# A change to a kernel

A Trainium2 kernel in raw Bass. Each change is traced through the code before it is run; then its result is given, and at the end why.

## The inputs

From the reference program:

~~~python
D_MODEL = 1024
BATCH = 1
SEQ = 512
DEPTH = 1
D_MIX = D_MODEL
NSA_HEADS = 8
NSA_KV_GROUPS = 2
NSA_HEAD_DIM = 64
NSA_HPG = NSA_HEADS // NSA_KV_GROUPS
CMP_BLOCK = 32
CMP_STRIDE = 16
CMP_HIDDEN = 256
SLC_BLOCK = 64
SLC_TOPK = 8
WINDOW = 512
FORCE_SCORE = 1e4
GLA_HEADS = 4
GLA_DK = 64
GLA_DV = 128
GLA_GATE_RANK = 16
GLA_TAU = 16.0
GLA_CHUNK = 64
ROPE_THETA = 500000.0
ROT_DIM = NSA_HEAD_DIM // 4
D_FF = 2816
CONV_W = 3
EPS = 1e-6
Q_BLOCK = 64
NEG = -1e30
NSA_Q_W = NSA_HEADS * NSA_HEAD_DIM
NSA_KV_W = NSA_KV_GROUPS * NSA_HEAD_DIM
GLA_QK_W = GLA_HEADS * GLA_DK
GLA_V_W = GLA_HEADS * GLA_DV
IN_SPLITS = [NSA_Q_W, 6 * NSA_KV_W, 3 * NSA_HEADS, GLA_QK_W, GLA_QK_W, GLA_V_W, GLA_GATE_RANK, GLA_V_W]
D_IN = sum(IN_SPLITS)
CHUNK = 64
N_META = 16
DN_HEADS = 8
DN_DK = 128
DN_DV = 256
DN_CONV = 4
DN_QK = DN_HEADS * DN_DK
DN_V = DN_HEADS * DN_DV
SB_HEADS = 8
SB_DH = 128
SB_W = SB_HEADS * SB_DH
SB_BLOCK = 128
D_FF_2 = -(-8 * D_MODEL // (3 * 256)) * 256
def setup_inputs(seed=0):
    out = dict(first_inputs(seed))
    for name, value in second_inputs(seed + 1).items():
        if name != "x":
            out[name + "_2"] = value
    return out
def setup_inputs(seed=0):
    import zlib
    import numpy as np
    out = dict(_drawn_inputs(seed))
    spreads = {}
    factors = {'nsa_q_norm': 8.0,
     'nsa_k_norm': 8.0,
     'cmp_pos_k': 8.0,
     'conv_b': 3.583,
     'norm_mix_gain_2': 5.141,
     'dn_out_norm_gain_2': 8.0,
     'sb_q_norm_gain_2': 27.957,
     'sb_k_norm_gain_2': 26.829,
     'norm_ffn_gain_2': 14.685}
    for name, (base, spread) in spreads.items():
        noise = np.random.default_rng([zlib.crc32(name.encode()), seed]).standard_normal(out[name].shape)
        drawn = base * np.exp(spread * noise) if base else spread * noise
        out[name] = __import__('jax').numpy.asarray(drawn.astype(out[name].dtype))
    for name, factor in factors.items():
        out[name] = (out[name] * factor).astype(out[name].dtype)
    return out
~~~

## The kernel

This version passes the check below. Parts that the changes do not touch are left out, as marked.

~~~python
from contextlib import ExitStack
import numpy as np
import concourse.bass as bass
from concourse import mybir
F32 = mybir.dt.float32
F32R = mybir.dt.float32r
ACT = mybir.ActivationFunctionType
ALU = mybir.AluOpType
AX = mybir.AxisListType
ds = bass.ds
P = 128
SEQ = 512
D = 1024
KT = D // P
TT = SEQ // P
META = 16
T2 = SEQ + META
HALF = T2 // 2
# ... lines 19 to 124 left out
def chunks_cols(w, c0, n, rows=slice(0, D)):
    a = w[rows, c0:c0 + n * P].reshape(KT, P, n, P)
    return a.transpose(2, 1, 0, 3).reshape(n, P, 1024)
def chunks_rows512(w, c0, groups=1):
# ... lines 129 to 197 left out
def chunk_product(K, pe, s, bank, x_hi, x_lo, ranges, indent=0):
# ... lines 199 to 209 left out
    K.cleared = K.live
    K.stage += 1
    K.live = [K.nc.alloc_semaphore(f"{n}_{K.stage}") for n in names]
    return K.live
def named_sems(K, *names):
    return dict(zip(names, sems(K, *names)))
def cst(K, name, rows=P):
    a, n = CONST_COLS[name]
    a1 = CONST_COLS["of block 1"][0]
    return K.const1[0:rows, a - a1:a - a1 + n] if a >= a1 else K.const[0:rows, a:a + n]
def par(K, name, rows=P):
# ... lines 221 to 249 left out
def residual_hi(K, act, z, d, gain, ready):
# ... lines 251 to 254 left out
    act.activation(K.sq[:, d % 2], K.h[:, d], ACT.Square).then_inc(z["squares"], 1)
# ... lines 256 to 259 left out
def residual_acc(K, dve, z, d):
# ... lines 261 to 263 left out
    dve.tensor_tensor(K.acc[:], K.sq[:, 0] if d == 1 else K.acc[:], K.sq[:, d % 2], ALU.add).then_inc(z["acc"], 1)
# ... lines 265 to 457 left out
TILES = (3, 0, 1, 2)
# ... lines 459 to 462 left out
def first_mixers(K, R, v):
# ... lines 464 to 499 left out
    with ExitStack() as c:
# ... lines 501 to 508 left out
        gates = scratch(K, c, "gates", [P, TT * 24])
# ... lines 510 to 516 left out
        with K.nc.Block() as block:
# ... lines 518 to 560 left out
            def _(pe):
                ident, tri = cst(K, "ident"), cst(K, "tri_incl")
# ... lines 563 to 578 left out
                def decayed_keys():
                    pe.wait_ge(z["k_decayed"], 1)
                    for f in range(2):
                        for t in range(TT):
                            tr = pe.transpose(K.ps[:, 4 + t // 2, 256 * (t % 2) + f * P:256 * (t % 2) + (f + 1) * P],
                                              ekd[:, f, t * P:(t + 1) * P], ident)
                    tr.then_inc(z["k_decayed_t"], 1)
# ... lines 586 to 619 left out
                def gate_rows():
                    pe.wait_ge(z["masked_t"], 4)
                    pe.wait_ge(z["cols_free"], 8)
                    for t in range(TT):
                        tr = pe.transpose(K.ps[:, 4, 24 * t:24 * t + 24], cols[0:24, 2, t * P:(t + 1) * P], cst(K, "ident", 24)[:, 0:24])
                    tr.then_inc(z["gates_t"], 1)
# ... lines 626 to 634 left out
                def k_transposes(b):
# ... lines 636 to 640 left out
                    for g in range(NSA_G):
                        for t in range(TT):
                            kb = ks[:, t, b, 64 * g:64 * g + 64]
                            pe.transpose(K.ps[0:64, 6 + g, t * P:(t + 1) * P], kb, ident)
                            tr = pe.matmul(K.ps[64:128, 6 + g, t * P:(t + 1) * P], kb, ident, start=True, stop=True, skip_group_check=True)
                        tr.then_inc(z["k_t"], 1)
                def gelu_transposes():
                    pe.wait_ge(z["gelu"], 1)
                    pe.wait_ge(z["gates_free"], 1)
                    for f in range(2):
                        tr = pe.transpose(K.ps[:, 4, f * P:(f + 1) * P], gl[:, f * P:(f + 1) * P], ident)
                    tr.then_inc(z["gelu_t"], 1)
# ... lines 653 to 666 left out
                def q_transposes(j):
# ... lines 668 to 672 left out
                    for i in range(4):
                        tr = pe.transpose(K.ps[:, 4 + j % 2, i * P:(i + 1) * P], q[:, TILES[j], i * P:(i + 1) * P], ident)
                    tr.then_inc(z["q_t"], 1)
# ... lines 676 to 684 left out
                def c_transposes(j):
                    pe.wait_ge(z["c_weights"], j + 1)
                    for i in range(4):
                        tr = pe.transpose(K.ps[:, c_bank(j), i * P:(i + 1) * P],
                                          sc[:, j, 2 * i:2 * i + 2].rearrange("p h n -> p (h n)"), ident)
                    tr.then_inc(z["c_t"], 1)
# ... lines 691 to 789 left out
                def scores(w):
                    if w >= N_STEPS:
                        return
                    (t, i), b = UNITS[w // 2], w % 2
                    ext, j = (t + 1) * P, 2 * b + i // 2
                    if w >= 2:
                        pe.wait_ge(z["probs"], w - 1)
                    for a in range(2):
                        pe.matmul(K.ps[:, 2 * b + a, 0:ext], R.qT[64 * a:64 * a + 64, i, t * P:(t + 1) * P],
                                  R.kT[64 * a:64 * a + 64, j, 0:ext], start=True, stop=False, skip_group_check=True)
                    for a in range(2):
                        mm = pe.matmul(K.ps[:, 2 * b + a, t * P:ext], ident_r[:], causal_r[:], start=False, stop=True, skip_group_check=True)
                    mm.then_inc(z["scores"], 1)
                def transposed(w):
                    t, i = UNITS[w // 2]
                    for a in range(2):
# ... lines 806 to 808 left out
                        for kt in range(t + 1):
                            tr = pe.transpose(K.ps[:, 4 + a, kt * P:(kt + 1) * P], pr[:, w % 3, a, kt * P:(kt + 1) * P], ident)
                        tr.then_inc(z[f"transposed_{a}"], 1)
                def values(w):
# ... lines 813 to 827 left out
                    mm.then_inc(z["pv"], 1)
# ... lines 829 to 846 left out
                for t in range(TT):
                    pe.wait_ge(z["o_gated"], t + 1)
                    for hh in range(GLA_H):
                        tr = pe.transpose(K.ps[:, t, hh * P:(hh + 1) * P], o[:, t, hh * P:(hh + 1) * P], ident)
                    tr.then_inc(z["o_t"], 1)
                values(N_STEPS - 1)
            @block.scalar
            def _(act):
                ch = K.act_chain
                act.wait_ge(z["gains_in"], 16)
                for k in range(KT):
# ... lines 858 to 865 left out
                    act.activation(K.sq[:, k % 2], K.h[:, k], ACT.Square).then_inc(z["squares"], 1)
# ... lines 867 to 886 left out
                def k_out(i):
                    act.wait_ge(z["k_t"], i + 1)
                    act.activation(R.kT[:, i], K.ps[:, 6 + i % 2, :], ACT.Copy).then_inc(z["k_free"], 1)
# ... lines 890 to 900 left out
                for c_ in range(N_IN):
# ... lines 902 to 925 left out
                    elif c_ == 7:
# ... lines 927 to 931 left out
                        act.activation(causal_r[:], cst(K, "causal"), ACT.Copy).then_inc(z["mask_made"], 1)
# ... lines 933 to 944 left out
                    elif c_ == 12:
# ... lines 946 to 948 left out
                        act.activation(gates[:], K.ps[:, 4, 0:96], ACT.Sigmoid).then_inc(z["gates_free"], 1)
# ... lines 950 to 1014 left out
                def pv_hi(w):
                    t, i = UNITS[w // 2]
                    if w % 2 == 1 and i == 3:
                        act.wait_ge(z["pv"], w + 1)
# ... lines 1019 to 1042 left out
            def _(dve):
# ... lines 1044 to 1256 left out
                def maximum(w):
                    if w < N_STEPS:
                        dve.wait_ge(z["scores"], w + 1)
# ... lines 1260 to 1262 left out
                def weights(w):
                    if w >= N_STEPS:
                        return
                    (t, i), b = UNITS[w // 2], w % 2
                    dve.wait_ge(z["probs"], w + 1)
                    ch.link(dve, dve.reciprocal(fc[:, w % 4], sm[:, w % 4]))
                    ch.link(dve, dve.tensor_tensor(fc[:, w % 4], fc[:, w % 4], gates4[:, t, 2 * i:2 * i + 2, 1 + b], ALU.mult))
                    p = pr[:, w % 3, 0, 0:(t + 1) * P]
                    dve.tensor_scalar(p, p, fc[:, w % 4, 0:1], None, ALU.mult).then_inc(z["weights_0"], 1)
# ... lines 1272 to 1299 left out
            def _(pool):
# ... lines 1301 to 1316 left out
                def weights(w):
                    t = UNITS[w // 2][0]
                    p = pr[:, w % 3, 1, 0:(t + 1) * P]
                    pool.wait_ge(z["weights_0"], w + 1)
                    pool.tensor_tensor(p, p, fc[:, w % 4, 1:2].to_broadcast([P, (t + 1) * P]), ALU.mult).then_inc(z["weights_1"], 1)
# ... lines 1322 to 1339 left out
def block1(K, v):
    with ExitStack() as c:
        R = Core()
        R.rows, R.cols = scratch(K, c, "rows", [P, 4 * 2048]), scratch(K, c, "cols", [P, 8 * 512])
        R.qT, R.kT = scratch(K, c, "qT", [P, 4, SEQ]), scratch(K, c, "kT", [P, 4, SEQ])
        K.const1 = scratch(K, c, "const_1", [P, v["const"].shape[1] - K.const.shape[1]])
# ... lines 1346 to 1357 left out
A_K = A_V + 4096
# ... lines 1359 to 1361 left out
M_DZ, M_BUF = 0, 8 * T2
A_SBK, A_SBV = A_V, A_V + 8 * T2
def mixed(K, at, *dims, rows=slice(0, P)):
    n = int(np.prod(dims))
    return shaped(K.mx_f[rows, at:at + n], dims)
GATE_BY = "p (g m j) -> p g m j"
class DeltaOutput:
    SEMS = ("o_squares", "o_mean", "o_root", "o_factor", "o_normed", "o_t", "o_silu", "o_gated", "o_hi", "o_lo")
    ORDER = [(j, f, p) for j in range(2) for f in range(2) for p in range(2)]
    def __init__(self, K, S, z):
        self.K, self.S, self.z = K, S, z
        self.dz = mixed(K, M_DZ, KT, SEQ)
        self.squares, self.ss, self.y = region(K, A_K, 16, DN_V), region(K, A_END, 48), region(K, A_ST, 2, SEQ)
    def act(self, act, step):
        K, z, ss = self.K, self.z, self.ss
# ... lines 1377 to 1398 left out
        K, z, ss = self.K, self.z, self.ss
# ... lines 1400 to 1425 left out
    def pe(self, pe, step):
        K, z = self.K, self.z
# ... lines 1428 to 1431 left out
        for f in range(2):
            if j:
                pe.wait_ge(z["o_gated"], 2 * f + 2)
            for m in range(8):
                tr = pe.transpose(K.ps[:, 4 + 2 * f + m // 4, P * (m % 4):P * (m % 4) + P], self.S.v[:, m, j, f * P:(f + 1) * P],
                                  cst(K, "ident"))
            tr.then_inc(z["o_t"], 1)
class HeadNorms:
    SEMS = ("n_squares", "n_sums", "n_factor", "n_spread", "n_normed")
    def __init__(self, K, z, sq, rt, heads, eps, scales, gains):
        self.K, self.z, self.sq, self.rt, self.heads, self.eps, self.scales, self.gains = K, z, sq, rt, heads, eps, scales, gains
    def square(self, act, i):
# ... lines 1444 to 1446 left out
        act.activation(self.sq[:, i % 4], self.heads[i], ACT.Square).then_inc(self.z["n_squares"], 1)
    def sums(self, pe, b):
# ... lines 1449 to 1451 left out
        for h, (a, e) in enumerate(FULL):
            for c in range(4):
                mm = pe.matmul(self.K.ps[32 * c:32 * c + 32, 4 + h, 0:HALF], cst(self.K, "pick"), self.sq[:, c, a:e],
                               start=True, stop=True)
        mm.then_inc(self.z["n_sums"], 1)
    def factor(self, act, b):
        K, rt = self.K, self.rt.rearrange("p (a b) -> p a b", a=2)
# ... lines 1459 to 1461 left out
        K.act_chain.link(act, act.activation(rt, K.ps[:, 4:6, 0:HALF], ACT.Ln, bias=self.eps))
        act.activation(rt, rt, ACT.Exp, scale=-0.5, bias=float(np.log(self.scales[b]))).then_inc(self.z["n_factor"], 1)
    def spread(self, pe, b, pair):
# ... lines 1465 to 1467 left out
        for h, (a, e) in enumerate(FULL):
            for c in (2 * pair, 2 * pair + 1):
                mm = pe.matmul(self.K.ps[:, 4 + 2 * (c % 2) + h, 0:HALF], cst(self.K, "first_row")[32 * c:32 * c + 32],
                               self.rt[32 * c:32 * c + 32, a:e], start=True, stop=True)
        mm.then_inc(self.z["n_spread"], 1)
    def scale(self, dve, b, pair):
        K = self.K
        dve.wait_ge(self.z["n_spread"], 2 * b + pair + 1)
        for c in range(2):
            i = 4 * b + 2 * pair + c
            x2 = self.heads[i].rearrange("p (a b) -> p a b", a=2)
            f, gain = K.ps[:, 4 + 2 * c:6 + 2 * c, 0:HALF], self.gains[b]
# ... lines 1480 to 1483 left out
class DeltaRows:
    SEMS = ("r_rows", "r_act", "r_dve")
    def __init__(self, K, S, z, vT, v_meta_t, grp):
        self.K, self.S, self.z, self.vT, self.v_meta_t, self.grp = K, S, z, vT, v_meta_t, grp
        self.hm = slice(32 + HG * grp, 32 + HG * grp + HG)
        self.done, self.bank_of, self.n_act, self.n_dve = 0, {}, 0, 0
    def unit_pe(self, pe, unit, bank):
        K, S, (kind, i, j) = self.K, self.S, unit
        out, ident = K.ps[:, bank], cst(K, "ident")
        for q in range(4):
            part = out[:, q * P:q * P + P]
            if kind == "k_meta":
                mm = pe.transpose(part[0:META], S.qk[:, HG + q, 0:META], ident)
            elif kind == "v_meta":
                mm = pe.transpose(part[0:META], self.v_meta_t[:, 4 * j + q], ident)
            elif kind == "v":
                mm = pe.transpose(part, self.vT[:, j, q % 2, 2 * i + q // 2].rearrange("p b n -> p (b n)"), ident)
            else:
                a = META + CH * (2 * i + q // 2)
                for p in range(2):
                    mm = pe.matmul(part[CH * p:CH * p + CH], S.qk[:, HG + 2 * (q % 2) + p, a:a + CH], ident, start=True, stop=True)
        mm.then_inc(self.z["r_rows"], 1)
    def unit_act(self, act, unit, bank, count):
        K, S, (kind, i, j) = self.K, self.S, unit
# ... lines 1508 to 1517 left out
        K, S, (kind, i, j) = self.K, self.S, unit
        dve.wait_ge(self.z["r_rows"], count)
        ps, a = K.ps[:, bank], 16 * self.grp + 4 * i
# ... lines 1521 to 1542 left out
def front(K, S, grp):
    lead = [("ab", 0)] if grp == 0 else [("sb_k", i) for i in range(KT)] + [("branch", i) for i in range(KT)]
    plan = lead + [("conv", i) for i in range(16)] + [("gate", 0)]
    n0, first = len(lead), K.at
    names = ("free", "tap", "conv", "silu", "h_out", "gate_out", "keys_out") + HeadNorms.SEMS + DeltaRows.SEMS
# ... lines 1548 to 1553 left out
    vT = mixed(K, M_DZ, KT * SEQ).rearrange("p (j f m b n) -> p j f m b n", j=2, f=2, m=8, b=2)
    v_meta_t = mixed(K, M_DZ + KT * SEQ, KT, META)
    zc, y = mixed(K, M_BUF, 2, T2 + 3), mixed(K, M_BUF + 2 * (T2 + 3), 2, T2)
    rt = mixed(K, M_BUF + 4 * T2 + 6, T2)
    at_ab = M_BUF + 5 * T2 + 6
    abT = mixed(K, at_ab, T2, rows=slice(0, 16))
    xa, e1, ea, bb = [mixed(K, at_ab + T2 + 40 * i, 40) for i in range(4)]
    pre = region(K, A_PRE, KT, SEQ)
    gate_dst = pre if grp == 0 else K.sq
    k_meta = K.sq[:, 0, 0:KT * META].rearrange("p (k m) -> p k m", k=KT)
    sq = region(K, A_K, 4, T2)
# ... lines 1565 to 1568 left out
    norms = HeadNorms(K, z, sq, rt, [conv_of(i)[0] for i in range(8)], EPS, (1.0, 128.0 ** -0.5), (None, None))
    rows = DeltaRows(K, S, z, vT, v_meta_t, grp)
# ... lines 1571 to 1574 left out
        earlier = [n for n in range(before) if ROW_UNITS[n][2] == bank]
# ... lines 1576 to 1580 left out
    with K.nc.Block() as block:
        @block.sync
        def _(sp):
            if grp == 0:
                sp.dma_start(K.h_dram, K.h[:]).then_inc(z["h_out"], 16)
                load_chunks(K, sp, first, len(plan))
                sp.wait_ge(z["h_out"], 16)
            else:
                sp.dma_start(K.gate_dram, pre).then_inc(z["gate_out"], 16)
                load_chunks(K, sp, first, 2 * KT)
                sp.wait_ge(z["free"], KT)
                sp.dma_start(K.keys_dram[:, :, META:T2], K.h[:]).then_inc(z["keys_out"], 16)
                sp.dma_start(K.keys_dram[:, :, 0:META], k_meta).then_inc(z["keys_out"], 16)
                load_chunks(K, sp, first + 2 * KT, len(plan) - 2 * KT)
# ... lines 1595 to 1597 left out
        def _(pe):
# ... lines 1599 to 1609 left out
            def beside(r):
# ... lines 1611 to 1613 left out
                if grp == 0 and r == 1:
                    ident = cst(K, "ident", 16)
                    pe.wait_ge(z["free"], 1)
                    for m in range(8):
                        for p in range(2):
                            pe.matmul(K.ps[CH * p:CH * p + CH, 6, 8 * m:8 * m + 8], abT[:, META + CH * m:META + CH * m + CH],
                                      ident[:, p:16:2], start=True, stop=True)
                    pe.transpose(K.ps[0:META, 7, 0:16], abT[:, 0:META], ident[:, 0:16]).then_inc(z["ab_rows"], 1)
                if grp == 0 and r == 4:
                    pe.wait_ge(z["g"], 1)
                    for b, name in ((4, "tri_incl"), (5, "tri_after")):
                        pe.matmul(K.ps[:, b, 0:32], cst(K, name), S.g[:, 0:32], start=True, stop=True)
                        pe.matmul(K.ps[0:META, b, 32:40], cst(K, name, META)[:, 0:META], S.g[0:META, 32:40], start=True, stop=True)
                    for p in range(2):
                        mm = pe.matmul(K.ps[:, 6, 32 * p:32 * p + 32], cst(K, "chunk_ones")[:, P * p:P * p + P], S.g[:, 0:32],
# ... lines 1629 to 1650 left out
            for u, (kind, i) in enumerate(plan):
                s, bank, r = first + u, 2 * (u % 2), u - n0
                if u >= 2:
                    pe.wait_ge(z["free"], u - 1)
# ... lines 1655 to 1668 left out
            pe.wait_ge(z["free"], len(plan))
# ... lines 1670 to 1672 left out
        def _(act):
            def silu(i):
# ... lines 1675 to 1677 left out
                else:
                    j, b, f = (i - 8) // 4, (i - 8) // 2 % 2, i % 2
                    act.activation(v_meta_t[:, i - 8], y[:, i % 2, 0:META], ACT.Silu)
                    act.activation(vT[:, j, f, :, b], y[:, i % 2, META:T2].rearrange("p (m n) -> p m n", n=CH), ACT.Silu).then_inc(z["silu"], 1)
# ... lines 1682 to 1710 left out
            for u, (kind, i) in enumerate(plan):
                r = u - n0
                if kind == "conv":
                    act.wait_ge(z["free"], u + 1)
# ... lines 1715 to 1727 left out
        def _(dve):
# ... lines 1729 to 1772 left out
            for u, (kind, i) in enumerate(plan):
                bank, r = 2 * (u % 2), u - n0
                both = K.ps[:, bank:bank + 2, 0:HALF]
                fac2 = K.fac.rearrange("p (a b) -> p a b", a=2)
                dve.wait_ge(K.s_used, first + u + 1)
                if kind == "conv":
# ... lines 1779 to 1782 left out
                    dve.tensor_tensor(zc[:, i % 2, 3:].rearrange("p (a b) -> p a b", a=2), both, fac2, ALU.mult).then_inc(z["free"], 1)
                    if i >= 1:
                        convolve(i - 1)
                elif kind == "ab":
                    dve.tensor_tensor(abT.rearrange("p (a b) -> p a b", a=2), both[0:16], fac2[0:16], ALU.mult).then_inc(z["free"], 1)
                elif kind == "gate":
                    if grp == 1:
                        dve.wait_ge(z["keys_out"], 32)
                    dve.tensor_tensor(gate_dst[:, i], K.ps[:, bank, :], K.fac[:, META:T2], ALU.mult).then_inc(z["free"], 1)
                    convolve(15)
                elif kind == "sb_k":
                    dve.tensor_tensor(k_meta[:, i], K.ps[:, bank, 0:META], K.fac[:, 0:META], ALU.mult)
                    dve.tensor_tensor(K.h[:, i].rearrange("p (a b) -> p a b", a=2), K.ps[:, bank:bank + 2, META:META + SEQ // 2],
                                      K.fac[:, META:T2].rearrange("p (a b) -> p a b", a=2), ALU.mult).then_inc(z["free"], 1)
                else:
                    if i == 0:
                        dve.wait_ge(z["gate_out"], 16)
                    dve.tensor_copy(pre[:, i], K.ps[:, bank, :]).then_inc(z["free"], 1)
# ... lines 1801 to 1805 left out
    K.at += len(plan)
# ... lines 1807 to 1811 left out
class Side:
    def __init__(self, first, n, dst, gate, s_out):
        self.first, self.n, self.s_out = first, n, s_out
        self.dst = [dst[:, c] if c < KT else gate(c - KT + 1) for c in range(n)]
        total = sum(w for _, w in SIDE_POINTS)
# ... lines 1817 to 1841 left out
def delta_rule(K, S, grp, n_side, dst, gate_dst):
# ... lines 1843 to 1855 left out
    with ExitStack() as c:
        own = K.h[:].rearrange("p a b -> p (a b)")
        ug, dt, lw, x1, a1, rr, x2 = [mixed(K, M_BUF + 8 * CH * i, 8, CH) for i in range(7)]
        a2, x4, a4, at = [shaped(own[:, 8 * CH * i:8 * CH * i + 8 * CH], (8, CH)) for i in range(4)]
        qd, nw = shaped(own[:, 32 * CH:48 * CH], (2, 2, 2 * P)), shaped(own[:, 48 * CH:64 * CH], (2, 8, CH))
# ... lines 1861 to 1871 left out
        def ones8():
            return cst(K, "ident_half").unsqueeze(1).unsqueeze(1).to_broadcast([P, 2, 4, CH])
# ... lines 1874 to 1878 left out
        def masks(name):
            return bc(cst(K, name), [P, 8, CH], 1)
        def meta_mask(name):
            return bc(cst(K, name, META)[:, M], [META, HG, META], 1)
        def m4(b):
            return b[M, 0:HG, M]
        with K.nc.Block() as block:
# ... lines 1886 to 1897 left out
            def _(pe):
# ... lines 1899 to 1935 left out
                def meta_flip(b, src):
                    for h in H4:
                        mm = pe.transpose(meta_bank(b)[:, h], m4(src)[:, h], cst(K, "ident", META)[:, M])
# ... lines 1939 to 1950 left out
                def turn(banks, src):
                    for k in range(4):
                        for r in range(2):
                            for c in range(2):
                                mm = pe.matmul(K.ps[half[c], banks[r], CH * k:CH * k + CH], entry(src, r, c, k),
                                               cst(K, "ident")[half[r], half[r]], start=True, stop=True)
                    return mm
                def flip(b, src):
                    for q, p in PAIRS:
                        mm = pe.matmul(quads(b)[half[p], q], entry(src, p, q // 4, q % 4), cst(K, "ident")[half[p], half[p]],
# ... lines 1961 to 1969 left out
                pe.matmul(K.ps[M, 0, 0:HG * META], cst(K, "ones", META)[:, M], m4(ug), start=True, stop=True).then_inc(z["gb"], 1)
# ... lines 1971 to 1985 left out
                for y in range(2):
# ... lines 1987 to 1989 left out
                    pe.matmul(K.ps[:, 0, :], cst(K, "same_half"), ug[:], start=True, stop=True).then_inc(z["gb"], 1)
                    for p in range(2):
                        mm = pe.matmul(K.ps[:, 1 + p, :], cst(K, "ones")[half[p]],
# ... lines 1993 to 2058 left out
            def _(dve):
# ... lines 2060 to 2108 left out
                for y in range(2):
                    if y:
                        dve.wait_ge(z["o"], 4 * y)
                    dve.tensor_tensor(ug[:], masks("tri_half"), gate(S.g, y, CH), ALU.mult).then_inc(z["ug"], 1)
                    dve.wait_ge(z["spread"], y + 1)
                    ch.link(dve, dve.tensor_tensor(ug[:], quads(0), gate(S.g_cum, y, CH), ALU.subtract))
                    dve.scalar_tensor_tensor(lw[:], ug[:], -1.0, masks("cap_strict"), ALU.mult, ALU.min).then_inc(z["caps"], 1)
                    dve.tensor_tensor(dt[:], ug[:], masks("cap_incl"), ALU.min).then_inc(z["caps"], 1)
# ... lines 2117 to 2127 left out
                    dve.tensor_tensor(x14, lw4, cst(K, "same16").unsqueeze(1).unsqueeze(1).to_broadcast([P, 4, 2, CH]),
# ... lines 2129 to 2137 left out
                    dve.tensor_tensor(x4[:], masks("ident_half"), quads(4), ALU.subtract).then_inc(z["kt_sb"], 1)
# ... lines 2139 to 2227 left out
            def _(pool):
                for y in range(2):
                    a = META + 2 * y * P
                    pool.wait_ge(z["exps_q"], y + 1)
                    pool.wait_ge(z["x8_sb"], y + 2)
# ... lines 2233 to 2240 stand in the diff
    keep, beta = mixed(K, 0, 2, T2), mixed(K, 2 * T2, 2, T2)
    sep, none = mixed(K, 4 * T2, 424), mixed(K, 4 * T2 + 424, T2)
    wT = mixed(K, 3072, 2, WT)
    w, left = shaped(K.nx_f[:, 0, 0:6 * 532], (6, 532)), shaped(K.nx_f[:, 1, 0:3 * 532], (3, 532))
    seen, unit = region(K, A_END + 128, P, dt=F32R), region(K, A_END + 256, P + 2, dt=F32R)
# ... lines 2246 to 2251 stand in the diff
    def small(ap):
        return ap[0:META].rearrange("p (a b) -> p a b", a=TT)[:, :, WT // TT - META:WT // TT]
    with K.nc.Block() as block:
        @block.tensor
        def _(pe):
            def product(out, h, a, n, start, extra=0):
                q = qT[:, h, META + a * P:META + a * P + P]
                for c in range(0, n, SEQ):
                    e = min(c + SEQ, n)
                    pe.matmul(out[:, c:e], q, kT[:, h, c:e], start=start, stop=False, skip_group_check=True)
                if h == 0 and a == 3:
                    pe.wait_ge(z["masks"], 2)
# ... lines 2264 to 2266 left out
            def scores(h, i):
                out = scores_at(h, i)
                if i == 0:
                    if h >= 2:
                        pe.wait_ge(z["factors"], 3 * h - 3)
                    mm = product(out, h, 3, T2, True)
                elif i == 1:
                    mm = product(out, h, 2, T2 - P, True)
                else:
                    pe.wait_ge(z["factors"], 3 * h + 1)
                    product(out, h, 1, SEP, True, 2)
                    mm = product(out[:, SEP + 2:], h, 0, META + P, False)
                mm.then_inc(z["scores"], 1)
            def turn(h, i):
                pe.wait_ge(z["w"], 3 * h + i + 1)
                if i == 0 and h >= 1:
                    pe.wait_ge(z["wt_c"], h)
                elif i == 1:
                    pe.wait_ge(z["wt_a"], h + 1)
                elif i == 2:
                    pe.wait_ge(z["wt_b"], h + 1)
                src = 3 * (h % 2)
                tiles = ([j * P for j in range(4)], [j * P for j in range(3)], [SEP + 2, 0, P])[i]
                for j, c in enumerate(tiles):
                    tr = pe.transpose(K.ps[:, TURN, j * P:(j + 1) * P], w[:, src + i, c:c + P], cst(K, "ident"))
                if i == 2:
                    for a, (k, c) in enumerate(((2, SEP + 2 + P), (2, 2 * P), (1, 3 * P), (0, 4 * P))):
                        tr = pe.matmul(K.ps[0:META, TURN, 3 * P + a * META:3 * P + (a + 1) * META], w[:, src + k, c:c + META],
                                       cst(K, "ident")[:, P - META:P], start=True, stop=True, skip_group_check=True)
                tr.then_inc(z["turned"], 1)
            def values(h):
                pe.wait_ge(z["wt_c"], h + 1)
                if h >= 1:
                    pe.wait_ge(z["o"], h)
                for j in range(TT + 1):
                    r, q0 = (P, j * P) if j < TT else (META, SEQ)
                    q0 -= META if j else 0
# ... lines 2304 to 2311 stand in the diff
                        scores(h + 1, i)
                    if i == 0 and h >= 1:
                        values(h - 1)
                    turn(h, i)
            values(SB_H - 1)
        @block.scalar
        def _(act):
            def factors(h, i):
                n = 3 * h + i
                act.wait_ge(z["scores"], n + 1)
                if n >= 2:
                    act.wait_ge(z["w"], n - 1)
                act.activation(keep[:, n % 2, 0:WIDTH[i]], scores_at(h, i), ACT.Sigmoid, scale=-1.0)
                act.activation(beta[:, n % 2, 0:WIDTH[i]], scores_at(h, i), ACT.Sigmoid).then_inc(z["factors"], 1)
            act.preload_act_table_set("sigmoid_and_others")
# ... lines 2327 to 2334 stand in the diff
                    factors(h + 1, 0)
                if h >= 1:
                    act.wait_ge(z["pv"], h)
                    act.activation(qT[:, h - 1, 0:SEQ], K.ps[:, OUT, :], ACT.Copy).then_inc(z["o"], 1)
                act.wait_ge(z["turned"], 3 * h + 1)
                if h == 0:
                    act.wait_ge(z["set"], 2)
                slot = wT[:, h % 2]
                tiles = slot[:, 0:TT * SEQ].rearrange("p (j q) -> p j q", j=TT)
                act.activation(tiles[:, :, 3 * P:4 * P], K.ps[:, TURN, :].rearrange("p (j q) -> p j q", j=TT), ACT.Copy).then_inc(z["wt_a"], 1)
                if more:
                    factors(h + 1, 1)
                    factors(h + 1, 2)
                act.wait_ge(z["turned"], 3 * h + 3)
                act.activation(tiles[:, 0, 0:2 * P], K.ps[:, TURN, 0:2 * P], ACT.Copy)
                act.activation(tiles[:, 1, P:2 * P], K.ps[:, TURN, 2 * P:3 * P], ACT.Copy)
                act.activation(small(slot), K.ps[0:META, TURN, 3 * P:3 * P + TT * META].rearrange("p (a b) -> p a b", a=TT),
                               ACT.Copy).then_inc(z["wt_c"], 1)
            act.wait_ge(z["pv"], SB_H)
            act.activation(qT[:, SB_H - 1, 0:SEQ], K.ps[:, OUT, :], ACT.Copy).then_inc(z["o"], 1)
        @block.vector
        def _(dve):
            def weights(h, i):
                n, e = 3 * h + i, WIDTH[i]
                dve.wait_ge(z["factors"], n + 1)
                if h >= 1:
                    dve.wait_ge(z["w"], n - 2)
                K.dve_chain.link(dve, dve.tensor_tensor_scan(left[:, i, 0:e][:, ::-1], keep[:, n % 2, 0:e][:, ::-1],
                                                             (sep if i == 2 else none)[:, 0:e][:, ::-1], 1.0, ALU.mult, ALU.add))
# ... lines 2364 to 2372 stand in the diff
                    weights(h + 1, 0)
                dve.wait_ge(z["turned"], 3 * h + 2)
                if h == 0:
                    dve.wait_ge(z["set"], 2)
                tiles = wT[:, h % 2, 0:TT * SEQ].rearrange("p (j q) -> p j q", j=TT)
                dve.tensor_copy(tiles[:, 0:3, 2 * P:3 * P], K.ps[:, TURN, 0:3 * P].rearrange("p (j q) -> p j q", j=3)).then_inc(z["wt_b"], 1)
                if more:
                    weights(h + 1, 1)
                    weights(h + 1, 2)
        @block.gpsimd
        def _(pool):
            pool.memset(none, 0.0)
            K.pool_chain.link(pool, pool.memset(sep, 0.0))
            pool.memset(sep[:, SEP:SEP + 2], 1.0)
            for i in range(3):
# ... lines 2388 to 2408 stand in the diff
            load_chunks(K, sp, first, 2)
            sp.dma_start(K.h[:], K.gate_dn_dram).then_inc(z["gate_in"], 16)
            load_chunks(K, sp, first + 2, 4)
            sp.wait_ge(z["o_t"], 4)
            sp.dma_start(kT, K.keys_dram).then_inc(z["keys_in"], 16)
            load_chunks(K, sp, first + 6, len(plan) - 6)
            sp.wait_ge(z["keys_in"], 16)
# ... lines 2416 to 2429 stand in the diff
                if kind == "branch":
                    if i == 0:
                        pe.wait_ge(z["o_lo"], KT)
# ... lines 2433 to 2443 left out
                if u in (16, 20):
                    if u == 16:
                        pe.wait_ge(z["q_n_normed"], 8)
# ... lines 2447 to 2463 stand in the diff
                    output.act(act, i)
                if u == 5:
                    act.wait_ge(z["free"], 4)
                    for i in range(4):
                        norms[0].square(act, i)
                if u == 6:
                    act.wait_ge(z["gate_in"], 16)
                    act.activation(g[:], g[:], ACT.Sigmoid).then_inc(z["gates"], 1)
                if u in (7, 11):
                    norms[0].factor(act, (u - 7) // 4)
                if u == 8:
                    act.wait_ge(z["free"], 8)
                    for i in range(4, 8):
                        norms[0].square(act, i)
                if u == 14:
                    act.wait_ge(z["keys_in"], 16)
                    act.wait_ge(z["q_n_sums"], 2)
                    for i in range(4):
                        norms[1].square(act, i)
                if u in (16, 20):
                    norms[1].factor(act, (u - 16) // 4)
# ... lines 2485 to 2499 stand in the diff
                dve.wait_ge(K.s_used, first + u + 1)
                if kind == "branch":
                    if i == 0:
                        dve.wait_ge(z["gates"], 1)
                    else:
                        dve.wait_ge(z["free"], u)
                    dve.tensor_tensor(yb[:, i % 2], K.ps[:, bank, :], pre[:, i], ALU.add).then_inc(z["free"], 1)
                    dve.wait_ge(z["free"], u + 1)
                    dve.tensor_tensor(pre[:, i], yb[:, i % 2], g[:, i], ALU.mult)
                elif kind == "q":
                    if i == 0:
# ... lines 2511 to 2517 stand in the diff
                if u in (9, 10, 13, 14):
                    norms[0].scale(dve, (u - 9) // 4, (u - 9) % 4)
                if u == 17:
# ... lines 2521 to 2527 stand in the diff
    z = named_sems(K, "free", "o_hi", "o_lo", "gate_in", "gates", "sum", "hi", "h_in")
    pre, g, y = region(K, A_PRE, KT, SEQ), mixed(K, KT * SEQ, KT, SEQ), region(K, A_ST, 2, SEQ)
    o_hi, o_lo = region(K, A_V, KT, SEQ, dt=F32R), region(K, A_K, KT, SEQ, dt=F32R)
    with K.nc.Block() as block:
        @block.sync
        def _(sp):
            sp.dma_start(g, K.gate_dram).then_inc(z["gate_in"], 16)
            load_chunks(K, sp, first, KT)
            sp.dma_start(K.h[:], K.h_dram).then_inc(z["h_in"], 16)
            sp.wait_ge(z["gate_in"], 16)
            sp.wait_ge(z["h_in"], 16)
        @block.tensor
        def _(pe):
            for i in range(KT):
                s = first + i
                pe.wait_ge(K.s_lo, s + 1)
                if i >= 4:
                    pe.wait_ge(z["free"], i - 3)
# ... lines 2546 to 2552 left out
        def _(act):
            for f in range(KT):
                act.activation(o_hi[:, f], qT[:, f, 0:SEQ], ACT.Copy).then_inc(z["o_hi"], 1)
            act.wait_ge(z["gate_in"], 16)
            for i in range(2):
                act.activation(g[:, 4 * i:4 * i + 4], g[:, 4 * i:4 * i + 4], ACT.Sigmoid).then_inc(z["gates"], 1)
            for i in range(KT):
                make_hi(K, act, first + i)
                act.wait_ge(z["sum"], i + 1)
                act.activation(K.mx_hi[:, i], y[:, i % 2], ACT.Copy).then_inc(z["hi"], 1)
        @block.vector
        def _(dve):
            for f in range(KT):
                dve.wait_ge(z["o_hi"], f + 1)
                dve.tensor_tensor(o_lo[:, f], qT[:, f, 0:SEQ], o_hi[:, f].bitcast(F32), ALU.subtract).then_inc(z["o_lo"], 1)
            for i in range(KT):
                dve.wait_ge(K.s_used, first + i + 1)
                if i % 4 == 0:
                    dve.wait_ge(z["gates"], i // 4 + 1)
                dve.tensor_tensor(y[:, i % 2], K.ps[:, i % 4, :], g[:, i], ALU.mult).then_inc(z["free"], 1)
                dve.wait_ge(z["free"], i + 1)
                dve.tensor_tensor(y[:, i % 2], y[:, i % 2], pre[:, i], ALU.add).then_inc(z["sum"], 1)
# ... lines 2575 to 2578 left out
def block2(K, v):
    with ExitStack() as c:
        at = next_place(K.nc)
        K.arena = scratch(K, c, "arena", [P, A_END + 512])
        K.arena_r = K.nc.alloc_sbuf_tensor_at("arena_split", [P, A_END + 512], F32R, offset=at)
        S = Core()
        S.g, S.g_cum, S.eg, S.beg, S.ea, S.beta = [region(K, A_S + 40 * i, 40) for i in range(6)]
        S.egl = region(K, A_S + 240, 2, 32)
        S.qk, S.v = region(K, A_QK, 8, T2), region(K, A_V, 8, 2, DN_V)
        S.k, S.kd = [region(K, at, 8, 2, P) for at in (A_K, A_KD)]
        S.state = region(K, A_ST, HG, DN_V)
        S.v_meta, S.kd_meta = region(K, A_ST, 1024, rows=slice(0, META)), region(K, A_END, 512, rows=slice(0, META))
        for grp in range(2):
            front(K, S, grp)
# ... lines 2593 to 2600 stand in the diff
    K = Core()
    K.live, K.cleared, K.uid = [], [], 0
    K.nc, K.stage, K.at, K.stream, K.n_stream = nc, 0, 0, v["stream"], n_stream
    def sb(name, shape, dt=F32):
        return ctx.enter_context(nc.sbuf_tensor(name, shape, dt))
    K.ps = ctx.enter_context(nc.psum_tensor("ps", [P, 8, 512], F32))
    K.raw = sb("raw", [P, RAW, 1024])
    K.whi, K.wlo = sb("whi", [P, HL, 1024], F32R), sb("wlo", [P, HL, 1024], F32R)
    K.h = sb("h_sb", [P, KT, SEQ])
    K.const, K.param = sb("const_sb", [P, CONST_COLS["of block 1"][0]]), sb("param_sb", [P, PARAM_N])
    at = next_place(nc)
    K.nx_hi, K.nx_lo = sb("nx_hi", [P, KT, T2], F32R), sb("nx_lo", [P, KT, T2], F32R)
    K.nx_f = nc.alloc_sbuf_tensor_at("nx_floats", [P, 2, KT * T2], F32, offset=at)
    K.s_out = ctx.enter_context(nc.semaphore("out_written"))
    at = next_place(nc)
    K.mx = sb("mixer_out", [P, 2, KT, SEQ], F32R)
    K.mx_hi, K.mx_lo = K.mx[:, 0], K.mx[:, 1]
    K.mx_f = nc.alloc_sbuf_tensor_at("mixer_floats", [P, 2 * KT * SEQ], F32, offset=at)
    K.meta_hi, K.meta_lo = sb("meta_hi", [P, KT, META], F32R), sb("meta_lo", [P, KT, META], F32R)
    K.fac, K.acc, K.sq = sb("fac", [P, T2]), sb("acc", [P, SEQ]), sb("sq", [P, 2, SEQ])
    K.t_ss, K.t_rs = sb("t_ss", [P, TT]), sb("t_rs", [P, TT])
    K.s_raw = [ctx.enter_context(nc.semaphore(f"raw_in_{i}")) for i in range(RAW)]
    K.s_hi, K.s_lo, K.s_used = [ctx.enter_context(nc.semaphore(n)) for n in ("hi_made", "lo_made", "chunk_used")]
    K.act_chain = Chain(ctx.enter_context(nc.semaphore("act_step")))
    K.dve_chain = Chain(ctx.enter_context(nc.semaphore("dve_step")))
    K.pool_chain = Chain(ctx.enter_context(nc.semaphore("pool_step")))
# ... lines 2627 to 2629 left out
def scratch(K, ctx, name, shape, dt=F32):
# ... lines 2631 to 2634 left out
        K = core_setup(nc, ctx, v, N_STREAM1 + N_STREAM2)
        K.h_dram, K.gate_dram, K.gate_dn_dram, K.keys_dram = v["h"], v["gate"], v["gate_dn"], v["keys"]
# ... lines 2637 to 2659 left out
~~~

## The check

Each version is built for the chip and then run in the instruction-level simulator with its race detector on. The run must end, and the outputs must be finite and agree with the reference within bounds. A version can fail by a data race, a semaphore race, a deadlock, NaN or inf, wrong values, a read of memory that it has not written, or a refusal by the build. The simulator fills memory that was never written with NaN and refuses most reads of bytes that still belong to an earlier tile. The race detector takes semaphore waits and drains, with what follows from them, as order. Queue order serves between TensorE's matmuls and transposes, except in the row-tile case below; on another engine it does not order a compute instruction's write after an earlier compute instruction's read, whatever the distance. It also counts as data races, when nothing orders them, two engines on one PSUM bank and 32-partition quadrant, reads included; two matmuls from different row tiles of one tiling mode into one bank and quadrant; and two Pool instructions in which different Q7 cores both read or both write the same 16 partitions, the cores being counted from each operand's start partition. A wait on an engine's compute instruction covers its earlier compute instructions. Most reads of SBUF or PSUM bytes last written under another tensor's name are refused, padding included.

## Change 1, to the kernel above

~~~diff
--- before.py
+++ after.py
@@ -2233,8 +2233,8 @@
                     q = S.qk[:, 0:HG, a:a + 2 * P].rearrange("p (j b) n -> p b j n", b=2)
                     pool.tensor_tensor(qd[:], qd[:], q, ALU.mult).then_inc(z["q_dec"], 1)
     K.at += n_side
-def stick_breaking(K, qT, kT, v):
-    z = named_sems(K, "set", "masks", "scores", "factors", "w", "turned", "wt_a", "wt_b", "wt_c", "pv", "o")
+def stick_breaking(K, qT, kT, vT, v):
+    z = named_sems(K, "set", "masks", "scores", "factors", "w", "turned", "wt_a", "wt_b", "wt_c", "pv", "o", "v_t", "v_act", "v_dve")
     SEP = META + 2 * P
     WIDTH = (T2, T2 - P, SEP + 2 + META + P)
     WT = TT * SEQ + SEQ
@@ -2246,6 +2246,11 @@
     flat = K.ps[:].rearrange("p a b -> p (a b)")
     rows = [(h, i) for h in range(SB_H) for i in range(3)]
     TURN, OUT = 6, 7
+    units = [(t, min(P, T2 - t * P), t * P, f) for f in range(2) for t in range(TT + 1)]
+    on_dve = (0, 1, 2, 6, 8)
+    def units_read(n):
+        mine = n in on_dve
+        return "v_dve" if mine else "v_act", sum((i in on_dve) == mine for i in range(n + 1))
     def scores_at(h, i):
         at = 3 * (h % 2) * SEQ + (0, 2 * SEQ, SEQ + META)[i]
         return flat[:, at:at + WIDTH[i]]
@@ -2304,8 +2309,24 @@
                     mm = pe.matmul(K.ps[:, OUT, q0:SEQ], v[0:r, j, h * P:(h + 1) * P], wT[0:r, h % 2, j * SEQ + q0:(j + 1) * SEQ],
                                    start=j == 0, stop=j == TT, skip_group_check=True)
                 mm.then_inc(z["pv"], 1)
-            for i in range(3):
-                scores(0, i)
+            def value_rows(*units_):
+                for n in units_:
+                    t, r, c0, f = units[n]
+                    if n >= 4:
+                        done = units_read(n - 4)
+                        pe.wait_ge(z[done[0]], done[1])
+                    for j in range(4):
+                        tr = pe.transpose(K.ps[0:r, 4 + n % 4, j * P:(j + 1) * P], vT[4 * f + j][:, c0:c0 + r], cst(K, "ident"))
+                    tr.then_inc(z["v_t"], 1)
+            value_rows(0)
+            scores(0, 0)
+            value_rows(1)
+            scores(0, 1)
+            value_rows(2, 3)
+            scores(0, 2)
+            value_rows(4, 5, 6, 7, 8, 9)
+            pe.wait_ge(z["v_act"], 5)
+            pe.wait_ge(z["v_dve"], 5)
             for h in range(SB_H):
                 for i in range(3):
                     if h + 1 < SB_H:
@@ -2327,8 +2348,16 @@
             act.activation(seen, cst(K, "sb_mask"), ACT.Copy)
             act.activation(unit[:, 0:P], cst(K, "ident"), ACT.Copy).then_inc(z["masks"], 1)
             act.activation(unit[:, P:P + 2], cst(K, "ident")[:, P - 1:P].to_broadcast([P, 2]), ACT.Copy, scale=-1.0).then_inc(z["masks"], 1)
-            for i in range(3):
-                factors(0, i)
+            def value_rows(*units_):
+                for n in units_:
+                    t, r, c0, f = units[n]
+                    act.wait_ge(z["v_t"], n + 1)
+                    act.activation(v[0:r, t, 512 * f:512 * f + 512], K.ps[0:r, 4 + n % 4, :], ACT.Copy).then_inc(z["v_act"], 1)
+            factors(0, 0)
+            factors(0, 1)
+            value_rows(3)
+            factors(0, 2)
+            value_rows(4, 5, 7, 9)
             for h in range(SB_H):
                 more = h + 1 < SB_H
                 if more:
@@ -2364,9 +2393,18 @@
                 if h >= 2:
                     dve.wait_ge(z["turned"], 3 * h - 3)
                 dve.tensor_tensor(w[:, n % 6, 0:e], beta[:, n % 2, 0:e], left[:, i, 1:e + 1], ALU.mult).then_inc(z["w"], 1)
+            def value_rows(*units_):
+                for n in units_:
+                    t, r, c0, f = units[n]
+                    dve.wait_ge(z["v_t"], n + 1)
+                    dve.tensor_copy(v[0:r, t, 512 * f:512 * f + 512], K.ps[0:r, 4 + n % 4, :]).then_inc(z["v_dve"], 1)
+            value_rows(0, 1, 2)
             dve.wait_ge(z["set"], 1)
-            for i in range(3):
-                weights(0, i)
+            weights(0, 0)
+            value_rows(6)
+            weights(0, 1)
+            value_rows(8)
+            weights(0, 2)
             for h in range(SB_H):
                 more = h + 1 < SB_H
                 if more:
@@ -2388,21 +2426,18 @@
                 last = pool.memset(left[:, i, WIDTH[i]:WIDTH[i] + 1], 1.0)
             last.then_inc(z["set"], 1)
             pool.memset(wT, 0.0).then_inc(z["set"], 1)
-def second_attention_products(K, S, qT, kT, v_rows):
+def second_attention_products(K, S, qT, kT, vT):
     plan = [(kind, i) for kind in ("q", "branch", "v") for i in range(KT)]
     first = K.at
-    names = ("free", "gate_in", "gates", "keys_in", "v_t", "v_act", "v_dve")
+    names = ("free", "gate_in", "gates", "keys_in")
     q_sems, k_sems = [tuple(f"{p}_{n}" for n in HeadNorms.SEMS) for p in "qk"]
     z = named_sems(K, *(names + DeltaOutput.SEMS + q_sems + k_sems))
-    vT = mixed(K, M_DZ, KT, T2)
     pre, g, yb = region(K, A_PRE, KT, SEQ), K.h, region(K, A_ST, 2, SEQ)
     output = DeltaOutput(K, S, z)
     buf = region(K, A_K + 1328, 5 * T2)
     norms = [HeadNorms(K, {n: z[f"{p}_{n}"] for n in HeadNorms.SEMS}, shaped(buf[:, 0:4 * T2], (4, T2)), buf[:, 4 * T2:5 * T2],
                        [x[:, i] for i in range(8)], 128 * EPS, (scale, scale), (gain, gain))
              for p, x, scale, gain in (("q", qT, 1.0, par(K, "sbq_gain")), ("k", kT, 128.0 ** 0.5, par(K, "sbk_gain")))]
-    units = [(t, min(P, T2 - t * P), t * P, f) for f in range(2) for t in range(TT + 1)]
-    unit_bank = [4, 5, 6, 7, 0, 1, 2, 3, 4, 5]
     with K.nc.Block() as block:
         @block.sync
         def _(sp):
@@ -2416,14 +2451,6 @@
             sp.wait_ge(z["gate_in"], 16)
         @block.tensor
         def _(pe):
-            def v_rows_of(a, b):
-                for n in range(a, b):
-                    t, r, c0, f = units[n]
-                    if n >= 8:
-                        pe.wait_ge(z[("v_act", "v_dve")[n % 2]], (n - 8) // 2 + 1)
-                    for j in range(4):
-                        tr = pe.transpose(K.ps[0:r, unit_bank[n], j * P:(j + 1) * P], vT[:, 4 * f + j, c0:c0 + r], cst(K, "ident"))
-                    tr.then_inc(z["v_t"], 1)
             for u, (kind, i) in enumerate(plan):
                 if u >= 2:
                     pe.wait_ge(z["free"], u - 1)
@@ -2447,17 +2474,8 @@
                     norms[1].sums(pe, (u - 16) // 4)
                 if u in (18, 19, 22, 23):
                     norms[1].spread(pe, (u - 18) // 4, (u - 18) % 4)
-            pe.wait_ge(z["k_n_normed"], 8)
-            pe.wait_ge(z["free"], len(plan))
-            v_rows_of(0, 10)
         @block.scalar
         def _(act):
-            def v_copies(a, b):
-                for n in range(a, b):
-                    if n % 2 == 0:
-                        t, r, c0, f = units[n]
-                        act.wait_ge(z["v_t"], n + 1)
-                        act.activation(v_rows[0:r, t, 512 * f:512 * f + 512], K.ps[0:r, unit_bank[n], :], ACT.Copy).then_inc(z["v_act"], 1)
             for u, (kind, i) in enumerate(plan):
                 make_hi(K, act, first + u)
                 if kind == "q":
@@ -2485,15 +2503,8 @@
                 if u == 17:
                     for i in range(4, 8):
                         norms[1].square(act, i)
-            v_copies(0, 10)
         @block.vector
         def _(dve):
-            def v_copies(a, b):
-                for n in range(a, b):
-                    if n % 2 == 1:
-                        t, r, c0, f = units[n]
-                        dve.wait_ge(z["v_t"], n + 1)
-                        dve.tensor_copy(v_rows[0:r, t, 512 * f:512 * f + 512], K.ps[0:r, unit_bank[n], :]).then_inc(z["v_dve"], 1)
             fac2 = K.fac.rearrange("p (a b) -> p a b", a=2)
             for u, (kind, i) in enumerate(plan):
                 bank = 2 * (u % 2)
@@ -2511,7 +2522,7 @@
                         dve.memset(qT[:, :, 0:META], 0.0)
                     dve.tensor_tensor(qT[:, i, META:T2], K.ps[:, bank, :], K.fac[:, META:T2], ALU.mult).then_inc(z["free"], 1)
                 else:
-                    dve.tensor_tensor(vT[:, i].rearrange("p (a b) -> p a b", a=2), K.ps[:, bank:bank + 2, 0:HALF], fac2, ALU.mult).then_inc(z["free"], 1)
+                    dve.tensor_tensor(vT[i].rearrange("p (a b) -> p a b", a=2), K.ps[:, bank:bank + 2, 0:HALF], fac2, ALU.mult).then_inc(z["free"], 1)
                 make_lo(K, dve, first + u)
                 if kind == "q":
                     output.dve(dve, i)
@@ -2521,7 +2532,6 @@
                     dve.wait_ge(z["keys_in"], 16)
                 if u in (18, 19, 22, 23):
                     norms[1].scale(dve, (u - 18) // 4, (u - 18) % 4)
-            v_copies(0, 10)
     K.at += len(plan)
 def merge_second(K, qT):
     first = K.at
@@ -2593,8 +2603,10 @@
             pre = region(K, A_PRE, KT, SEQ)
             delta_rule(K, S, grp, 2 * KT - 1, mixed(K, M_DZ, KT, SEQ), (lambda i: pre[:, i]) if grp == 0 else (lambda i: K.sq[:, i % 2]))
         qT, kT, v_rows = region(K, A_QK, SB_H, T2), region(K, A_SBK, SB_H, T2), region(K, A_SBV, 5, 1024)
-        second_attention_products(K, S, qT, kT, v_rows)
-        stick_breaking(K, qT, kT, v_rows)
+        own = K.h[:].rearrange("p a b -> p (a b)")
+        vT = [own[:, T2 * i:T2 * i + T2] for i in range(KT - 1)] + [K.sq.rearrange("p a b -> p (a b)")[:, 0:T2]]
+        second_attention_products(K, S, qT, kT, vT)
+        stick_breaking(K, qT, kT, vT, v_rows)
         merge_second(K, qT)
     out_ffn(K, False, par(K, "g_ffn2"), None, v["out"])
 def core_setup(nc, ctx, v, n_stream):
~~~

### Trace

**Step 1. Hunks in order.**
- `stick_breaking` takes `vT`; semaphores `v_t`, `v_act`, `v_dve` move into it.
- New `units`, `on_dve`, `units_read`.
- PE: `value_rows` into PSUM banks 4 to 7, interleaved with `scores(0, i)`, then waits for 5 and 5.
- ACT: copies units 3, 4, 5, 7, 9 into `v`, interleaved with `factors(0, i)`.
- DVE: copies units 0, 1, 2, 6, 8, interleaved with `weights(0, i)`.
- `second_attention_products`: `vT` leaves `mixed(K, M_DZ, KT, T2)`, `v_rows_of` and `v_copies` go, and with them PE's waits on `k_n_normed` and `free`.
- DVE's v write targets `vT[i]`.
- `block2`: `vT` is seven slices of `K.h` and one of `K.sq`.

**Step 2. Sizes of the new `vT`.** T2 = 528. Slices 0 to 6 end at 7·528 = 3696, within `K.h`'s 8·512 = 4096 floats. Slice 7 takes 528 of `K.sq`'s 1024. `K.sq.rearrange` is called on a handle made by `sb`, the same kind of object as `K.fac`, on which the code calls `.rearrange`. Each element is a [128, 528] AP, so `vT[i].rearrange("p (a b) -> p a b", a=2)` gives 2×264, matching `K.ps[:, bank:bank + 2, 0:HALF]`. The output is fp32 in SBUF with one PSUM input, which is legal for DVE.

**Step 3. Does writing `vT` into `K.h` race with the gate reads?** `g = K.h` is read by DVE in `dve.tensor_tensor(pre[:, i], yb[:, i % 2], g[:, i], ALU.mult)`, which has no increment, and queue order does not order a DVE write after a DVE read.
- u=16 writes floats 0..527, which are g[:,0] and part of g[:,1], read at u=8 and 9. At u=10, `dve.wait_ge(z["free"], u + 1)` waits on an instruction later than both reads. Ordered.
- A middle trip, u=19, writes 1584..2111: g[:,3] and g[:,4], read at u=11, 12. Covered by the waits at u=13.
- u=22 writes 3168..3695: g[:,6] and the first 112 floats of g[:,7]. The g[:,7] read is at u=15, whose own `free` increment precedes it. At u=22, PE first does `pe.wait_ge(z["free"], u - 1)` = 21, met by the DVE write of u=20, which is later than the u=15 read. DVE then waits `K.s_used` ≥ first+23, raised by PE after that wait. The chain closes.

ACT's in-place sigmoid of `g` is ordered through `gates`. The DMA into `K.h` precedes it by `gate_in`.

**Step 4. `K.sq`, written at u=23.** Earlier uses: group 1's gate staging (`K.sq[:, i % 2]`), stored to `gate_dn_dram`, and `k_meta`, stored under `keys_out`, which the group 1 gate write waits for at 32. The completion wait of the gate stores is in left-out lines of `delta_rule`; yet SP loads `K.h` from that DRAM tensor at the start of this block, and DVE waits `gates`, which follows `gate_in`. The norms square into `buf`, and `DeltaOutput.squares` is an arena region. No printed line of this block or of `stick_breaking` uses `K.sq` otherwise.

**Step 5. Names and contents.** Bytes are written through `K.h` and `K.sq` and read through the same tensors, so no alias is crossed. Slice i gets all 528 columns before any read. `K.h`'s next load, `sp.dma_start(K.h[:], K.h_dram)`, is in the merge block, so the residual is not lost.

**Step 6. Do the removed end waits leave the block edge open?** PE formerly waited for `k_n_normed` and `free`. Now PE's first transpose reads DVE's writes across a Block edge. The implementation of that edge is not printed. The kernel leans on it for compute engines: the last `qT` copy in `stick_breaking` raises `o` to a value that no wait in that block or the next asks for, and the merge block reads `qT` at once. DMAs get explicit tail waits. The same edge covers `buf` (A_K+1328..A_K+3967), which lies inside `v_rows` (A_K+128..A_K+5247), and norms' reads of banks 4 to 7.

**Step 7. PSUM banks at the start of `stick_breaking`.** For h=0, `scores_at` gives floats 0..527, 1024..1423 and 528..945: banks 0, 1, 2. Units use banks 4+n%4. The h=1 scores occupy banks 3, 4, 5, TURN is 6 and OUT is 7. All of those come after `pe.wait_ge(z["v_act"], 5)` and `pe.wait_ge(z["v_dve"], 5)`. Counts: DVE has five units, ACT five. So transposes clearing written-bits in 4 to 7 never touch an open score group in 0 to 2.

**Step 8. Reuse within the units.** `units_read(n-4)`:
- n=4: unit 0, `v_dve` 1.
- n=5: unit 1, `v_dve` 2.
- n=6: unit 2, `v_dve` 3.
- n=7: unit 3, `v_act` 1.
- n=8: unit 4, `v_act` 2.
- n=9: unit 5, `v_act` 3.

The engines' orders are DVE 0,1,2,6,8 and ACT 3,4,5,7,9, so each count names the intended copy, and each semaphore has one incrementing engine. PE's `v_t` runs 1 to 10 and each reader waits n+1.

**Step 9. Is there a cycle?** PE: v0, s0 (needs `masks` 2, raised by ACT first), v1, s1, v2, v3, s2 (needs `factors` 1), v4 to v9.
- ACT: `factors(0,0)` and `factors(0,1)` need scores 1, 2; unit 3 needs v_t 4, issued before s2; `factors(0,2)` needs scores 3 and w ≥ 1.
- DVE: units 0, 1, 2 need v_t 3; `weights(0,0)` needs factors 1 and gives w=1; unit 6 needs v_t 7, for which v4, v5, v6 need only `v_dve` 1 to 3. Then `weights(0,1)` needs factors 2; unit 8 needs v_t 9.
- v8 needs `v_act` 2, unit 4, after `factors(0,2)`, whose w ≥ 1 is already up. v9 needs `v_act` 3.
- `weights(0,2)` needs factors 3. Everything drains, and scores(1,0) follows.

**Step 10. Shapes and values.** n=4: t=4, r=16, c0=512; `vT[j][:, 512:528]` transposes to `K.ps[0:16, 4, ...]`, copied to `v[0:16, 4, 0:512]`. n=9: bank 5, f=1, `vT[4..7]`, columns 512..1023. Together the units fill just the rows that `values` reads, `v[0:r, j, ...]`, and head h maps to `vT[h]`. `values(0)` comes after PE's waits for 5 and 5. Copies write fp32 to SBUF. ACT's Copy is in every table set, by the Trainium skill's page on ScalarE LUTs.

**Step 11. Overlap with this block's scratch.** `keep`, `beta`, `sep`, `none`, `wT` fill floats 0..8191 of the mixer area, where the old `vT` would have clashed; the new one is elsewhere. `w` and `left` are in `nx_f`; `seen` and `unit` are past A_END. Added DVE copies sit between chained scans without sharing their bytes.

**Step 12. Weighing.** No fault was met. The riskiest new access is the DVE write of `vT[6]` over g[:,7], closed by PE's `pe.wait_ge(z["free"], u - 1)` followed by DVE's `K.s_used` wait; the Block edge of step 6 and `K.sq`'s unseen users carry the remaining doubt. The forecast is a pass.

Verdict before the run: it passes the check (chance of passing: 86 in 100).

### Result

The version passed the check.

## Why change 1 passed

A near version failed with a data race:

~~~text
PsumBankConflict: PSUM bank conflict (core 0): PE WRITE(ps) and the earlier Activation READ(ps) both use PSUM bank 4, partitions 0-31, and nothing orders them: the earlier instruction is Activation instruction #909 and engine PE is only synchronized with Activation instructions through #908.
Prior Instruction I-15833 : ACT Activation wait:S[v_t_8]>=9 out=[dt.float32@arena_35_set+16448:[[18368, 128], [1, 512]]] in=[dt.float32@ps_set+2048:[[4096, 128], [1, 512]], 0, 1, 0] func=ActivationFunctionType.Copy  update:S[v_act_8]++1
[cut]
~~~

From that version to this one (the hunks that bear on the fault; 3 others are left out):

~~~diff
--- before.py
+++ after.py
@@ -2306,25 +2310,26 @@
                                    start=j == 0, stop=j == TT, skip_group_check=True)
                 mm.then_inc(z["pv"], 1)
-            def value_rows(n):
-                t, r, c0, f = units[n]
-                if n >= 2:
-                    pe.wait_ge(z[("v_act", "v_dve")[n % 2]], n // 2)
-                for j in range(4):
-                    tr = pe.transpose(K.ps[0:r, 4 + n % 2, j * P:(j + 1) * P], vT[4 * f + j][:, c0:c0 + r], cst(K, "ident"))
-                tr.then_inc(z["v_t"], 1)
+            def value_rows(*units_):
+                for n in units_:
+                    t, r, c0, f = units[n]
+                    if n >= 4:
+                        done = units_read(n - 4)
+                        pe.wait_ge(z[done[0]], done[1])
+                    for j in range(4):
+                        tr = pe.transpose(K.ps[0:r, 4 + n % 4, j * P:(j + 1) * P], vT[4 * f + j][:, c0:c0 + r], cst(K, "ident"))
+                    tr.then_inc(z["v_t"], 1)
+            value_rows(0)
             scores(0, 0)
+            value_rows(1)
             scores(0, 1)
-            value_rows(0)
-            value_rows(1)
+            value_rows(2, 3)
             scores(0, 2)
-            for n in range(2, 10):
-                value_rows(n)
+            value_rows(4, 5, 6, 7, 8, 9)
+            pe.wait_ge(z["v_act"], 5)
+            pe.wait_ge(z["v_dve"], 5)
             for h in range(SB_H):
                 for i in range(3):
                     if h + 1 < SB_H:
                         scores(h + 1, i)
-                    if i == 0 and h == 1:
-                        pe.wait_ge(z["v_act"], 5)
-                        pe.wait_ge(z["v_dve"], 5)
                     if i == 0 and h >= 1:
                         values(h - 1)
~~~

The easiest place to break is PE's move from value transposes to the next head's scores. `scores_at(1, 0)` starts at float 1536 and runs to 2063, so it enters PSUM bank 4. `scores_at(1, 2)` covers 2064 to 2481, also bank 4, and `scores_at(1, 1)` is in bank 5. Units 4 and 8 use bank 4, units 5 and 9 bank 5.

Here `pe.wait_ge(z["v_act"], 5)` and `pe.wait_ge(z["v_dve"], 5)` stand before `for h in range(SB_H)`, so all ten copies are finished before `scores(1, 0)`.

The near version kept these waits inside the loop under `if i == 0 and h == 1`, after every `scores(1, i)`. Its last ACT wait before `scores(1, 0)` was unit 8's `n // 2` = 4, which covers units 0, 2, 4 and 6. ACT's copy of unit 8, the read with `wait:S[v_t_8]>=9`, was uncovered. The message says so: a PE write and an Activation read on bank 4, with PE one Activation instruction short. The part of the message shown does not print the PE instruction; it is likely `scores(1, 0)`.

The deciding rule, that two engines on one bank and 32-partition quadrant need an order, reads included, is in the check's text and in the Trainium skill's page on PSUM.

The trace in hindsight. The forecast was right. Step 7 decided it: it places the h=1 scores in banks 3, 4 and 5 and sets both waits for 5 before them. Steps 8 and 9 close the bank reuse and the cycle. Recounted: the `v_act` and `v_dve` counts for n=4 to 9, the write of floats 3168..3695 over 112 floats of g[:,7], and `buf` inside `v_rows` all hold. Step 4 rested on left-out lines of `delta_rule` for the gate stores, and step 6 on a Block edge that is not printed. The pass settles both doubts for the simulator only; a chip run is not run.

To carry over. When transposes borrow PSUM banks that a later loop's matmuls will write, turn each later output's offset and width into banks and check that the wait on the last borrowed copy stands before the first such matmul, not merely before the copied data is used.
